# A change to a kernel

A Trainium2 kernel in raw Bass. Each change is traced through the code before it is run; then its result is given, and at the end why.

## The inputs

From the reference program:

~~~python
D_MODEL = 1024
BATCH = 1
SEQ = 256
DEPTH = 1
DEC_BATCH = 8
DEC_SEQ = 8
PAST_LEN = 2048
PAGE_SIZE = 128
N_META = 16
HA_HEADS = 4
HA_DK = 128
HA_DV = 128
HA_QK = HA_HEADS * HA_DK
HA_WIDTH = HA_HEADS * HA_DV
HA_IN = 2 * HA_QK + 2 * HA_WIDTH
HA_CHUNK = 64
HB_HEADS = 8
HB_HEAD = 64
HB_WIDTH = HB_HEADS * HB_HEAD
LORA_W = 64
LORA_A = 64
LORA_G = 128
RWKV_IN = 3 * HB_WIDTH + LORA_W + LORA_A + LORA_G
D_IN = HA_IN + RWKV_IN
MIX_WIDTH = HA_WIDTH + HB_WIDTH
PEER_HEADS = 8
N_KEYS = 128
N_EXPERTS = N_KEYS * N_KEYS
D_KEY = 256
PEER_TOPK = 16
PEER_BLOCK = 256
EPS = 1e-6
GN_EPS = 64e-5
kernel_name = 'hymba_hgrn2_rwkv7_peer_step'
_drawn_inputs = setup_inputs
def setup_inputs(seed: int = 0) -> dict:
    key = jax.random.key(seed)
    ks = iter(jax.random.split(key, 40))
    nrm = lambda shape, scale: scale * jax.random.normal(next(ks), shape, jnp.float32)
    return {
        'x_prompt': nrm((BATCH, SEQ, D_MODEL), 1.0),
        'x_sample': nrm((DEC_BATCH, DEC_SEQ, D_MODEL), 1.0),
        'state_hgrn': nrm((DEPTH, DEC_BATCH, HA_HEADS, HA_DK, HA_DV), 0.5),
        'state_rwkv': nrm((DEPTH, DEC_BATCH, HB_HEADS, HB_HEAD, HB_HEAD), 0.3),
        'state_shift': nrm((DEPTH, DEC_BATCH, RWKV_IN), 1.0),
        'meta_tokens': nrm((N_META, D_MODEL), 1.0),
        'norm1': 1.0 + nrm((DEPTH, D_MODEL), 0.02),
        'w_in': nrm((DEPTH, D_MODEL, D_IN), D_MODEL ** -0.5),
        'lb_theta': nrm((DEPTH + 1, HA_QK), 0.3),
        'hgrn_norm': 1.0 + nrm((DEPTH, HA_WIDTH), 0.02),
        'mu_shift': jax.random.uniform(next(ks), (DEPTH, RWKV_IN), jnp.float32),
        'w0': jax.random.uniform(next(ks), (DEPTH, HB_WIDTH), jnp.float32, -5.0, 0.5),
        'w_w2': nrm((DEPTH, LORA_W, HB_WIDTH), 0.05),
        'a0': nrm((DEPTH, HB_WIDTH), 0.1),
        'a_w2': nrm((DEPTH, LORA_A, HB_WIDTH), 0.05),
        'g_w2': nrm((DEPTH, LORA_G, HB_WIDTH), LORA_G ** -0.5),
        'k_k': 0.85 + nrm((DEPTH, HB_WIDTH), 0.05),
        'k_a': 1.0 + nrm((DEPTH, HB_WIDTH), 0.05),
        'r_k': nrm((DEPTH, HB_WIDTH), 0.1),
        'ln_w': 1.0 + nrm((DEPTH, HB_WIDTH), 0.02),
        'ln_b': nrm((DEPTH, HB_WIDTH), 0.01),
        'w_out': nrm((DEPTH, MIX_WIDTH, D_MODEL), 0.5 * MIX_WIDTH ** -0.5),
        'norm2': 1.0 + nrm((DEPTH, D_MODEL), 0.02),
        'peer_wq': nrm((DEPTH, D_MODEL, PEER_HEADS * D_KEY), D_MODEL ** -0.5),
        'peer_keys': nrm((DEPTH, 2, N_KEYS, D_KEY // 2), (D_KEY // 2) ** -0.5),
        'peer_u': nrm((DEPTH, N_EXPERTS, D_MODEL), D_MODEL ** -0.5),
        'peer_v': nrm((DEPTH, N_EXPERTS, D_MODEL), 0.5),
        'norm_f': 1.0 + nrm((D_MODEL,), 0.02),
    }
def setup_inputs(seed=0):
    import zlib
    import numpy as np
    out = dict(_drawn_inputs(seed))
    spreads = {}
    factors = {'hgrn_norm': 3.094, 'ln_w': 3.539, 'ln_b': 15.288, 'norm_f': 9.692}
    for name, (base, spread) in spreads.items():
        noise = np.random.default_rng([zlib.crc32(name.encode()), seed]).standard_normal(out[name].shape)
        drawn = base * np.exp(spread * noise) if base else spread * noise
        out[name] = jnp.asarray(drawn.astype(out[name].dtype))
    for name, factor in factors.items():
        out[name] = (out[name] * factor).astype(out[name].dtype)
    return out
~~~

## The kernel

This version passes the check below. Parts that the changes do not touch are left out, as marked.

~~~python
from contextlib import ExitStack
import numpy as np
import concourse.bass as bass
from concourse import mybir
ALU = mybir.AluOpType
ACT = mybir.ActivationFunctionType
AX = mybir.AxisListType.X
F32 = mybir.dt.float32
F32R = mybir.dt.float32r
U32 = mybir.dt.uint32
P = 128
D = 1024
KD = D // P
META, SEQ, NS, LS = 16, 256, 8, 8
PROMPT = META + SEQ
SAMP0 = 288
C = SAMP0 + NS * LS
TW = [128, 128, C - 256]
HA, HB, HN = 4, 8, 64
FB = 14
# ... lines 21 to 25 left out
NMASK = 12
(M_ID, M_BU, M_BL, M_EU, M_SU, M_IU, M_TBU, M_TBL, M_TIU, M_HI, M_HO, M_B64) = range(NMASK)
def shape_constants():
# ... lines 29 to 45 left out
    col = np.arange(C)
# ... lines 47 to 60 left out
    misc = np.concatenate([restart, seq9, np.broadcast_to(np.arange(P, dtype=np.float32), (P, P)),
                           np.broadcast_to(pat.reshape(1, 288), (P, 288)), sum_h, sum_r, spread8.reshape(P, 4 * P)], axis=1)
    return m, np.ascontiguousarray(misc.astype(np.float32))
NMISC = C + 9 + P + 288 + 28 + 4 * P
def build_program(nc, inp, out):
    with ExitStack() as whole:
        names = [0]
        def sem(name):
            names[0] += 1
            return whole.enter_context(nc.semaphore(f"{name}_{names[0]}"))
        links = [0]
        dve_chain = sem("dve_chain")
        def linker(eng, s):
            def link(ins):
                links[0] += 1
                ins.then_inc(s, 1)
                eng.wait_ge(s, links[0])
            return link
        class Mem:
            def __init__(self):
                self.ctx = ExitStack()
            def sb(self, name, shape, dt=F32):
                names[0] += 1
                return self.ctx.enter_context(nc.sbuf_tensor(f"{name}_{names[0]}", shape, dt))
            def ps(self, name, shape):
                names[0] += 1
                return self.ctx.enter_context(nc.psum_tensor(f"{name}_{names[0]}", shape, F32))
            def free(self):
                self.ctx.close()
        base = Mem()
        ident = base.sb("identity", [P, P])
        iota = base.sb("iota", [P, P])
# ... lines 93 to 97 left out
        masks = mask_mem.sb("masks", [P, NMASK, P])
        misc = mask_mem.sb("misc", [P, NMISC])
        restart = misc[:, 0:C]
        seq9 = misc[:, C:C + 9]
        pat16 = misc[:, C + 9 + P:C + 9 + P + 144]
        pat8 = misc[:, C + 9 + P + 144:C + 9 + P + 288]
        own = C + 9 + P + 288
# ... lines 105 to 110 stand in the diff
        mix_mem = Mem()
        mixT = mix_mem.sb("mixT", [P, 8, C])
        zb_mem = Mem()
        zbT = zb_mem.sb("zbT", [P, FB, 289 + 9 * NS])
        za_mem = Mem()
        qT = za_mem.sb("qT", [P, HA, C])
        fT = za_mem.sb("fT", [P, HA, C])
        kT = za_mem.sb("kT", [P, HA, C])
# ... lines 119 to 157 stand in the diff
                        act.wait_ge(sq_done, i)
# ... lines 159 to 243 stand in the diff
                        act.activation(sig[:, n % 2, 0], pz[:, bank, 0:C], ACT.Sigmoid).then_inc(z_act, 1)
                    elif kind == "f":
                        act.activation(sig[:, n % 2, 0], pz[:, bank, 0:C], ACT.Sigmoid)
                        act.activation(sig[:, n % 2, 1], pz[:, bank, 0:C], ACT.Sigmoid, scale=-1.0).then_inc(z_act, 1)
                    else:
                        act.activation(zbT[:, i, 1:289], pz[:, bank, 0:288], ACT.Copy)
                        act.activation(zbT[:, i, 289:361].rearrange("p (s l) -> p s l", l=9)[:, :, 1:9],
                                       pz[:, bank, 288:C].rearrange("p (s l) -> p s l", l=8),
                                       ACT.Copy).then_inc(z_act, 1)
# ... lines 253 to 278 stand in the diff
                        dve.tensor_tensor(dst[:, i], pz[:, bank, 0:C], sig[:, n % 2, 0], ALU.mult).then_inc(z_dve, 1)
                    else:
                        dve.tensor_scalar(fT[:, i], sig[:, n % 2, 0], lbt[:, 1, i:i + 1], lbt[:, 0, i:i + 1],
                                          ALU.mult, ALU.add)
                        dve.tensor_scalar(kT[:, i], sig[:, n % 2, 1], lbt[:, 1, i:i + 1], None,
                                          ALU.mult).then_inc(z_dve, 1)
        t2.free()
# ... lines 286 to 311 left out
        with nc.Block() as block:
            @block.gpsimd
            def _(pool):
                pool.memset(prod16[:], 0.0).then_inc(prod_zero, 1)
                pool.memset(prod8[:], 0.0).then_inc(prod_zero, 1)
                pool.memset(suf16[:], 1.0).then_inc(prod_zero, 1)
                pool.memset(suf8[:], 1.0).then_inc(prod_zero, 1)
# ... lines 319 to 402 left out
            def _(act):
                for i in range(3):
                    act.wait_ge(kt_full, i + 1)
                    act.activation(ktok[0:TW[i], i], psK[0:TW[i]], ACT.Copy).then_inc(kt_free, 1)
# ... lines 407 to 409 left out
        s_mem = Mem()
        sts = s_mem.sb("sts", [P, NCH, HA, P])
        sth = s_mem.sb("sth", [P, NS, HA, P])
        stn = s_mem.sb("stn", [P, NS, HA, P])
        vexp = s_mem.sb("vexp", [P, 2, NS, P])
        osq = s_mem.sb("osq", [P, HA, C])
        rsh = s_mem.sb("rsh", [8, 2, 1, C])
# ... lines 417 to 425 stand in the diff
                sp.dma_start(sth[:], inp["state_h"]).then_inc(hs_in, 16)
                sp.wait_ge(st_ready, NCH)
                sp.dma_start(out["hgrn_p"], sts[:, NCH - 1]).then_inc(hst_out, 16)
                sp.wait_ge(st_ready, NCH + 2 * HA)
                sp.dma_start(out["hgrn_s"], stn[:]).then_inc(hst_out, 16)
                sp.wait_ge(hst_out, 32)
            @block.tensor
            def _(pe):
                for c in range(NCH):
                    if c >= 4:
                        pe.wait_ge(kv_free, c - 3)
# ... lines 437 to 475 left out
            def _(pool):
                for h in range(HA):
                    if h >= 2:
                        pool.wait_ge(kv_full, NCH + 2 * (h - 1))
                    pool.tensor_tensor(vexp[0:96, h % 2], vtok[0:96, 2, h:h + 1, :].to_broadcast([96, NS, P]),
                                       seq9[0:96, 0:NS].unsqueeze(2).to_broadcast([96, NS, P]), ALU.mult) \
                        .then_inc(vexp_ready, 1)
            @block.vector
            def _(dve):
                for c in range(NCH):
# ... lines 486 to 494 left out
                    ins.then_inc(st_ready, 1)
                    dve.wait_ge(st_ready, c + 1)
                    dve.sem_inc(kv_free, 1)
                dve.wait_ge(hs_in, 16)
                for h in range(HA):
                    for g in range(2):
                        n = NCH + 2 * h + g
                        dve.wait_ge(kv_full, n + 1)
                        for s in range(4):
                            ins = dve.scalar_tensor_tensor(out=stn[:, 4 * g + s, h], in0=sth[:, 4 * g + s, h],
                                                           scalar=f8[:, h, 4 * g + s:4 * g + s + 1],
                                                           in1=kv[:, n % 4, P * s:P * s + P], op0=ALU.mult, op1=ALU.add)
# ... lines 507 to 520 stand in the diff
            @block.scalar
            def _(act):
                for h in range(HA):
                    act.wait_ge(o_full, h + 1)
                    act.activation(osq[:, h], po[:, h, 0:C], ACT.Square).then_inc(sq_ready, 1)
                act.wait_ge(ms_full, 1)
                act.activation(rsh[0:8, 0, 0], kv[0:8, 0, 0:C], ACT.Sqrt, bias=epsc[0:8, 0:1], scale=1.0 / P) \
                    .then_inc(rt_h, 1)
# ... lines 529 to 569 left out
            def _(sp):
                sp.dma_start(lora[:], inp["lora"].rearrange("p (a f) -> p a f", a=2)).then_inc(lora_in, 16)
                sp.wait_ge(sh_done, 2)
                sp.dma_start(out["shift"], sh_out[:]).then_inc(shout, 16)
                sp.wait_ge(shout, 16)
            @block.gpsimd
            def _(pool):
                pool.memset(ARx[64:128, :, 0::2], 0.0).then_inc(zeroed, 1)
                pool.wait_ge(zeroed, 1)
                pool.memset(ARx[0:64, :, 1::2], 0.0).then_inc(zeroed, 1)
                pool.wait_ge(zeroed, 2)
                pool.memset(bk[:], 0.0).then_inc(zeroed, 1)
                pool.memset(vr[:], 0.0).then_inc(zeroed, 1)
                pool.tensor_copy(sh_out[:, :, 0:1], zbT[:, :, PROMPT:PROMPT + 1]).then_inc(sh_done, 1)
                pool.tensor_copy(sh_out[:, :, 1:1 + NS], samp(zbT)[:, :, :, 8]).then_inc(sh_done, 1)
# ... lines 585 to 669 left out
                    dve.scalar_tensor_tensor(out=zm[:, f, 0:SAMP0], in0=zm[:, f, 0:SAMP0], scalar=col("mu", f),
                                             in1=zbT[:, f, 1:289], op0=ALU.mult, op1=ALU.add)
                    dve.scalar_tensor_tensor(out=zs8(zm)[:, f], in0=zs8(zm)[:, f], scalar=col("mu", f),
                                             in1=samp(zbT)[:, f, :, 1:9], op0=ALU.mult, op1=ALU.add).then_inc(zm_done, 1)
# ... lines 674 to 757 left out
        for i, q, name, _, _, _, who in ops:
# ... lines 759 to 762 left out
        with nc.Block() as block:
            @block.tensor
            def _(pe):
                for i in range(3):
                    w, cs = TW[i], slice(P * i, P * i + TW[i])
                    first = order6.index((i, 0, "N2"))
                    for n in range(NSC):
# ... lines 770 to 775 left out
                        bank = pb6[:, n % 8]
                        if n < 8:
                            j, kind = divmod(n, 2)
# ... lines 779 to 805 left out
            def _(dve):
                dn = 0
                for i in range(3):
# ... lines 809 to 814 left out
                    for n in range(NSC):
                        dve.wait_ge(sc_full, NSC * i + n + 1)
                        bank = pb6[0:w, n % 8, :, 0:w]
                        j, kind = divmod(n, 2)
# ... lines 819 to 877 left out
        with nc.Block() as block:
            @block.sync
            def _(sp):
                sp.dma_start(ss[:], inp["state_r"]).then_inc(rs_in, 16)
                sp.wait_ge(st_done, 5)
                sp.dma_start(out["rwkv_p"], st[:, 0]).then_inc(rst_out, 16)
                sp.wait_ge(ns_free, 4)
                sp.dma_start(out["rwkv_s"], ss[:]).then_inc(rst_out, 16)
            @block.gpsimd
            def _(pool):
                pool.memset(xb[:], 0.0).then_inc(z7, 1)
                pool.memset(ub[:], 0.0).then_inc(z7, 1)
                for h in range(HB):
                    if h >= 2:
                        pool.wait_ge(spread_used, h - 1)
                    pool.tensor_tensor(uv[0:96, h % 2, 1], vr[0:96, 2, hv(h)].unsqueeze(1).to_broadcast([96, 9, HN]),
                                       seq9[0:96].unsqueeze(2).to_broadcast([96, 9, HN]), ALU.mult).then_inc(spread, 1)
# ... lines 895 to 1035 left out
            def _(act):
# ... lines 1037 to 1044 left out
                act.activation(ub[0:96], psU[0:96], ACT.Copy).then_inc(u_ready, 1)
                act.wait_ge(y_full, 5)
                act.activation(yT[:, :, 256:C], psY[:, 0:384].rearrange("p (j t) -> p j t", j=4), ACT.Copy).then_inc(y_taken, 1)
# ... lines 1048 to 1051 left out
        m9 = Mem()
        wo = m9.sb("wo", [P, 8, D])
        x1 = m9.sb("x1", [P, 3, D])
        xn9 = m9.sb("xn9", [P, 3, D])
        rs9 = m9.sb("rs9", [P, 16])
        r8 = m9.sb("r8", [8, 2, C])
        ps9 = Mem()
# ... lines 1059 to 1083 stand in the diff
                    return pe.matmul(pmix[0:TW[i], 2 * i + g], mixT[:, f, P * i:P * i + TW[i]],
                                     wo[:, f, 512 * g:512 * g + 512], start=f == 0, stop=f == 7)
                for j in range(4):
                    if j >= 2:
                        pe.wait_ge(c_ready, j - 1)
# ... lines 1089 to 1095 stand in the diff
                    if f == 0:
                        pe.wait_ge(c_ready, 4)
                        pe.wait_ge(ysq_ready, 4)
                        for j in range(4):
                            ins = pe.matmul(pstat[0:8, 0, 0:C], row_sum_r(j), ysq[:, j], start=j == 0, stop=j == 3)
                        ins.then_inc(var_full, 1)
                    if f == 1:
                        pe.wait_ge(inv_ready, 1)
                        for j in range(4):
                            if j >= 2:
                                pe.wait_ge(y_scaled, j - 1)
                            pe.matmul(pstat[:, j % 2, 0:C], spread8(j), r8[:, 1], start=True, stop=True).then_inc(spread_full, 1)
                def transposes(i):
                    w = TW[i]
                    pe.wait_ge(rn9, i + 1)
                    for n in range(KD * i, KD * i + KD):
                        if n == 0:
                            pe.wait_ge(y_scaled, 4)
                        if n % 4 == 0 and n >= 8:
                            pe.wait_ge(xl_done, n // 4 - 1)
                        ins = pe.transpose(ptr[:, n // 4 % 2, n % 4, 0:w], xn9[0:w, i, P * (n % KD):P * (n % KD) + P],
                                           ident[0:w, 0:w])
                        if n % 4 == 3:
                            ins.then_inc(tr9_full, 1)
                for i in range(3):
                    for f in range(4, 8):
# ... lines 1122 to 1128 stand in the diff
                    if i:
                        transposes(i - 1)
                transposes(2)
            @block.scalar
            def _(act):
                for j in range(4):
                    act.wait_ge(c_ready, j + 1)
                    act.activation(ysq[:, j], yc[:, j], ACT.Square).then_inc(ysq_ready, 1)
                act.wait_ge(var_full, 1)
                act.activation(r8[:, 0], pstat[0:8, 0, 0:C], ACT.Sqrt, bias=epsc[0:8, 1:2], scale=1.0 / HN).then_inc(sd_ready, 1)
                def root(i):
                    w = TW[i]
                    act.wait_ge(x1_ready, i + 1)
# ... lines 1142 to 1145 left out
                def high(i):
                    for n in range(KD * i, KD * i + KD):
                        if n % 4 == 0:
                            act.wait_ge(tr9_full, n // 4 + 1)
                        for a, b, c0 in KEEP[i]:
                            ins = act.activation(xh[:, n % KD, c0:c0 + b - a], ptr[:, n // 4 % 2, n % 4, a:b], ACT.Copy,
                                                 scale=col("norm2", n % KD))
                        if n % 4 == 3:
                            ins.then_inc(xh_done, 1)
# ... lines 1155 to 1158 left out
            def _(dve):
                link = linker(dve, dve_chain)
                for j in range(4):
                    dve.wait_ge(mu_full, j + 1)
                    dve.scalar_tensor_tensor(out=yc[:, j], in0=pstat[:, j % 2, 0:C], scalar=-1.0 / HN, in1=yT[:, j],
                                             op0=ALU.mult, op1=ALU.add).then_inc(c_ready, 1)
                dve.wait_ge(sd_ready, 1)
                dve.reciprocal(r8[:, 1], r8[:, 0]).then_inc(inv_ready, 1)
                for j in range(4):
                    dve.tensor_scalar(yc[:, j], yc[:, j], col("ln_w", j), None, ALU.mult)
                    ins = dve.tensor_scalar(bonusT[:, j], bonusT[:, j], col("ln_b", j), None, ALU.add)
                link(ins)
                for j in range(4):
                    dve.wait_ge(spread_full, j + 1)
                    dve.tensor_tensor(yc[:, j], yc[:, j], pstat[:, j % 2, 0:C], ALU.mult).then_inc(y_scaled, 1)
                dve.wait_ge(y_scaled, 4)
# ... lines 1175 to 1181 stand in the diff
                    dve.tensor_tensor(x1[0:w, i], x1[0:w, i], pmix[0:w, 2 * i:2 * i + 2].rearrange("p a b -> p (a b)"),
                                      ALU.add).then_inc(x1_ready, 1)
                    dve.wait_ge(rt9, i + 1)
                    dve.reciprocal(rs9[0:w, 6 + i:7 + i], rs9[0:w, 3 + i:4 + i]).then_inc(rc9, 1)
                    dve.wait_ge(rc9, i + 1)
                    dve.tensor_scalar(xn9[0:w, i], x1[0:w, i], rs9[0:w, 6 + i:7 + i], None, ALU.mult).then_inc(rn9, 1)
                def low(i):
                    for n in range(KD * i, KD * i + KD):
                        if n % 4 == 0:
                            dve.wait_ge(xh_done, n // 4 + 1)
# ... lines 1192 to 1260 left out
        with nc.Block() as block:
# ... lines 1262 to 1287 left out
            def _(pool):
                pool.memset(hflat[:, CLEAN:DIRTY], 1.0).then_inc(ones_set, 1)
                def low(u, n):
                    pool.wait_ge(t_hi, n)
                    pool.tensor_tensor(wide(lo[u % 4]), raw[u // 2][:, u % 2], wide(hi[u % 4]),
                                       ALU.subtract).then_inc(lo_pool, 1)
# ... lines 1294 to 1302 left out
            def _(act):
                def high(u, landed, n, reuse=True):
                    if u % 2 == 0:
                        act.wait_ge(t_in[u // 2], landed)
                    if reuse:
                        act.wait_ge(t_mm, n - 3)
                    act.activation(wide(hi[u % 4]), raw[u // 2][:, u % 2], ACT.Copy).then_inc(t_hi, 1)
# ... lines 1310 to 1432 left out
            def _(dve):
                link = linker(dve, dve_chain)
                def low(u, n):
                    dve.wait_ge(t_hi, n)
                    dve.tensor_tensor(wide(lo[u % 4]), raw[u // 2][:, u % 2], wide(hi[u % 4]),
                                      ALU.subtract).then_inc(lo_dve, 1)
# ... lines 1439 to 1550 left out
            def _(sp):
                def step(i, first):
                    for u in range(4):
                        if not first:
                            sp.wait_ge(v_lo, 4 * i + (u - 3))
                        src = inp["v"][bass.ds(2 * i + u // 2, 1), :, 512 * (u % 2):512 * (u % 2) + 512]
                        sp.dma_start(raw[u][:], src.rearrange("b p n -> p (b n)")).then_inc(v_in[u], 16)
                step(0, True)
                with sp.Fori(1, STEPS) as i:
                    step(i, False)
# ... lines 1561 to 1604 left out
        ring.free()
        big_mem.free()
        m14 = Mem()
        oT = m14.sb("oT", [P, KD, NT])
        x2 = m14.sb("x2", [P, 3, D])
# ... lines 1610 to 1627 stand in the diff
                    act.activation(oT[:, j], acc[:, j, 0:NT], ACT.Copy).then_inc(o_taken, 1)
                for i, (c0, w) in enumerate(PT):
                    act.wait_ge(y_sum, i + 1)
                    if i:
                        act.wait_ge(sq14d, i)
                    act.activation(sq14[0:w], x2[0:w, i], ACT.Square, accum_out=rs14[0:w, i:i + 1]).then_inc(sq14d, 1)
                    act.wait_ge(sq14d, i + 1)
                    act.activation(rs14[0:w, 3 + i:4 + i], rs14[0:w, i:i + 1], ACT.Sqrt, bias=epsc[0:w, 0:1],
                                   scale=1.0 / D).then_inc(rt14, 1)
            @block.tensor
            def _(pe):
                pe.wait_ge(o_taken, KD)
                for i, (c0, w) in enumerate(PT):
                    for j in range(KD):
                        ins = pe.transpose(acc[0:w, 2 * i + j // 4, P * (j % 4):P * (j % 4) + P], oT[:, j, c0:c0 + w], ident[:])
                    ins.then_inc(y_full14, 1)
# ... lines 1644 to 1650 stand in the diff
                                      ALU.add).then_inc(y_sum, 1)
                for i, (c0, w) in enumerate(PT):
                    dve.wait_ge(rt14, i + 1)
                    link(dve.reciprocal(rs14[0:w, 6 + i:7 + i], rs14[0:w, 3 + i:4 + i]))
                    dve.scalar_tensor_tensor(out=x2[0:w, i], in0=x2[0:w, i], scalar=rs14[0:w, 6 + i:7 + i], in1=nf[0:w],
                                             op0=ALU.mult, op1=ALU.mult).then_inc(y_done, 1)
# ... lines 1657 to 1663 stand in the diff
    FEAT[_name] = NFEAT
    NFEAT += _n
_OUTS = {
    "y": (NT, D),
# ... lines 1668 to 1671 left out
    "shift": (P, FB, 1 + NS),
}
def layout(inputs):
    a = {k: np.asarray(v) for k, v in inputs.items()}
    f32 = np.float32
    rows = np.concatenate([a["meta_tokens"], a["x_prompt"][0], np.zeros((SAMP0 - PROMPT, D), f32),
# ... lines 1678 to 1684 stand in the diff
    wq = a["peer_wq"][0].reshape(KD, P, 16, P).transpose(2, 1, 0, 3)
    out = {
        "x_rows": rows.reshape(3, P, D),
# ... lines 1688 to 1695 stand in the diff
        "lora": np.concatenate([np.concatenate([a["w_w2"][0], a["a_w2"][0]], axis=0), a["g_w2"][0]], axis=1),
        "w_out": a["w_out"][0].reshape(8, P, D).transpose(1, 0, 2),
        "w_q": wq,
        "keysT": a["peer_keys"][0].transpose(2, 0, 1),
        "uT": a["peer_u"][0].reshape(NK, NK, KD, P).transpose(0, 3, 2, 1),
        "v": a["peer_v"][0].reshape(NK, NK, D),
# ... lines 1702 to 1704 left out
def kernel(**inputs):
# ... lines 1706 to 1709 left out
    inp = {k: nc.dram_tensor(f"in_{k}", v.shape, mybir.dt.from_np(v.dtype), kind="ExternalInput").ap()
# ... lines 1711 to 1726 left out
~~~

## The check

Each version is built for the chip and then run in the instruction-level simulator with its race detector on. The run must end, and the outputs must be finite and agree with the reference within bounds. A version can fail by a data race, a semaphore race, a deadlock, NaN or inf, wrong values, a read of memory that it has not written, or a refusal by the build. The simulator fills memory that was never written with NaN and refuses most reads of bytes that still belong to an earlier tile.

## Change 1, to the kernel above

~~~diff
--- before.py
+++ after.py
@@ -105,6 +105,7 @@
         row_sum_h = lambda j: misc[:, own + 6 - 2 * j:own + 14 - 2 * j]
         row_sum_r = lambda j: misc[:, own + 20 - 2 * j:own + 28 - 2 * j]
         spread8 = lambda j: misc[0:8, own + 28 + P * j:own + 28 + P * j + P]
+        rows_in, rows_out = sem("rows_in"), sem("rows_out")
         x1_dram = nc.dram_tensor("x1_scratch", [NT, D], F32).ap()
         def col(name, i=0, n=1):
             return feat[:, FEAT[name] + i:FEAT[name] + i + n]
@@ -119,39 +120,108 @@
         zoT = za_mem.sb("zoT", [P, HA, C])
         vtok = za_mem.sb("vtok", [P, 3, HA, P])
         in_mem = Mem()
-        xnT = in_mem.sb("xnT", [P, KD, C])
-        wslot = in_mem.sb("wslot", [P, 4, KD, P])
-        wzi = in_mem.sb("wzi", [P, KD, 512])
+        xnh = in_mem.sb("xnh", [P, KD, C], F32R)
+        xnl = in_mem.sb("xnl", [P, KD, C], F32R)
+        wraw = in_mem.sb("wraw", [P, 4, D])
+        whi = in_mem.sb("whi", [P, 2, D], F32R)
+        wlo = in_mem.sb("wlo", [P, 2, D], F32R)
         sig = in_mem.sb("sig", [P, 2, 2, C])
         shift0 = in_mem.sb("shift0", [P, FB, NS])
         lbt = in_mem.sb("lbt", [P, 6, HA])
-        t1 = Mem()
-        x = t1.sb("x", [P, 3, D])
-        sq = t1.sb("sq", [P, D])
-        rs = t1.sb("rs", [P, 16])
-        pst = t1.ps("pst", [P, 2, 4, P])
-        x_in, c_in = sem("x_in"), sem("c_in")
-        sq_done, rt_done, rstd_done, xn_done = (sem(n) for n in ("sq", "rt", "rstd", "xn"))
-        tr_full, tr_free = sem("tr_full"), sem("tr_free")
-        const_ready = sem("const_ready")
+        x = in_mem.sb("x", [P, 3, D])
+        norm_row = in_mem.sb("norm_row", [P, D])
+        sq = in_mem.sb("sq", [P, D])
+        rs = in_mem.sb("rs", [P, 16])
+        t2 = Mem()
+        pz = t2.ps("pz", [P, 6, 512])
+        pst = t2.ps("pst", [P, 2, 4, P])
+        tiles = [("q", i) for i in range(4)] + [("f", i) for i in range(4)] + [("o", i) for i in range(4)] + \
+                [("b", i) for i in range(FB)]
+        NF = len(tiles)
+        NZI = 4
+        ITEMS = NZI + NF
+        NBANK = 6
+        w_in_slot = [sem(f"w_in_slot{i}") for i in range(4)]
+        (norm_in, c_in, m_in, sh_in, sq_done, rt_done, rstd_done, xn_done, tr_full, tr_hi, tr_lo, const_ready,
+         w_hi, w_lo, item_done, z_act, z_dve, z_tok, a2, shift_copied) = (sem(n) for n in (
+             "norm_in", "c_in", "m_in", "sh_in", "sq_done", "rt_done", "rstd_done", "xn_done", "tr_full", "tr_hi",
+             "tr_lo", "const_ready", "w_hi", "w_lo", "item_done", "z_act", "z_dve", "z_tok", "a2", "shift_copied"))
         with nc.Block() as block:
             @block.sync
             def _(sp):
-                sp.dma_start(x[:], inp["x_rows"].rearrange("k p d -> p k d")).then_inc(x_in, 16)
-                sp.dma_start(masks[:], inp["masks"]).then_inc(c_in, 16)
-                sp.dma_start(misc[:], inp["misc"]).then_inc(c_in, 16)
+                sp.dma_start(x[:], inp["x_rows"].rearrange("k p d -> p k d")).then_inc(rows_in, 16)
+                sp.dma_start(norm_row[:], inp["norm1"].to_broadcast([P, D])).then_inc(norm_in, 16)
+                sp.dma_start(ident[:], inp["masks"][:, M_ID]).then_inc(c_in, 16)
                 sp.dma_start(feat[:], inp["feat"]).then_inc(c_in, 16)
-                sp.dma_start(ident[:], inp["masks"][:, M_ID]).then_inc(c_in, 16)
-                sp.dma_start(iota[:], inp["misc"][:, C + 9:C + 9 + P]).then_inc(c_in, 16)
+                for n in range(ITEMS):
+                    if n >= 4:
+                        sp.wait_ge(w_lo, n - 3)
+                    sp.dma_start(wraw[:, n % 4], inp["w_in"][n]).then_inc(w_in_slot[n % 4], 16)
+                    if n == 3:
+                        sp.dma_start(shift0[:], inp["shift0"]).then_inc(sh_in, 16)
+                        sp.dma_start(masks[:], inp["masks"]).then_inc(m_in, 16)
+                        sp.dma_start(misc[:], inp["misc"]).then_inc(m_in, 16)
+                        sp.dma_start(iota[:], inp["misc"][:, C + 9:C + 9 + P]).then_inc(m_in, 16)
+                sp.wait_ge(m_in, 48)
             @block.gpsimd
             def _(pool):
                 pool.memset(epsc[:, 0:1], EPS).then_inc(const_ready, 1)
                 pool.memset(epsc[:, 1:2], GN_EPS).then_inc(const_ready, 1)
                 pool.memset(epsc[:, 2:3], 0.0).then_inc(const_ready, 1)
                 pool.memset(zbT[:, :, 0:1], 0.0).then_inc(const_ready, 1)
+            @block.tensor
+            def _(pe):
+                pe.wait_ge(c_in, 32)
+                for n in range(6):
+                    i, g = divmod(n, 2)
+                    if g == 0:
+                        pe.wait_ge(xn_done, i + 1)
+                    if n >= 2:
+                        pe.wait_ge(tr_lo, n - 1)
+                    for j in range(4):
+                        ins = pe.transpose(pst[:, g, j, :], x[:, i, 512 * g + P * j:512 * g + P * j + P], ident[:])
+                    ins.then_inc(tr_full, 1)
+                pe.wait_ge(tr_hi, 6)
+                for m in range(NZI):
+                    pe.wait_ge(w_hi, m + 1)
+                    for a, b in ((xnh, whi), (xnl, whi), (xnh, wlo)):
+                        if m == 0 and a is xnl:
+                            pe.wait_ge(tr_lo, 6)
+                        if b is wlo:
+                            pe.wait_ge(w_lo, m + 1)
+                        for i in range(3):
+                            for k in range(2):
+                                ins = pe.matmul(pz[0:TW[i], i, :], a[:, 2 * m + k, P * i:P * i + TW[i]],
+                                                b[:, m % 2, 512 * k:512 * k + 512], start=m == 0 and b is whi and a is xnh
+                                                and k == 0, stop=m == NZI - 1 and b is wlo and k == 1)
+                    ins.then_inc(item_done, 1)
+                for n in range(NF):
+                    m, bank = NZI + n, (n + 3) % NBANK
+                    if n >= NBANK:
+                        if n - NBANK < 12:
+                            pe.wait_ge(z_dve, n - NBANK + 1)
+                        else:
+                            pe.wait_ge(z_act, n - NBANK + 1)
+                    elif n >= 3:
+                        pe.wait_ge(z_tok, n - 2)
+                    pe.wait_ge(w_hi, m + 1)
+                    for k in range(KD):
+                        for a in (xnh, xnl):
+                            pe.matmul(pz[:, bank, 0:C], whi[:, m % 2, P * k:P * k + P], a[:, k], start=k == 0 and a is xnh,
+                                      stop=False)
+                    pe.wait_ge(w_lo, m + 1)
+                    for k in range(KD):
+                        ins = pe.matmul(pz[:, bank, 0:C], wlo[:, m % 2, P * k:P * k + P], xnh[:, k], start=False,
+                                        stop=k == KD - 1)
+                    ins.then_inc(item_done, 1)
             @block.scalar
             def _(act):
-                act.wait_ge(x_in, 16)
+                def high(m):
+                    act.wait_ge(w_in_slot[m % 4], 16 * (m // 4 + 1))
+                    if m >= 2:
+                        act.wait_ge(item_done, m - 1)
+                    act.activation(whi[:, m % 2], wraw[:, m % 4], ACT.Copy).then_inc(w_hi, 1)
+                act.wait_ge(rows_in, 16)
                 act.wait_ge(const_ready, 4)
                 for i in range(3):
                     if i:
@@ -159,85 +229,24 @@
                     act.activation(sq[:], x[:, i], ACT.Square, accum_out=rs[:, i:i + 1]).then_inc(sq_done, 1)
                 act.wait_ge(sq_done, 3)
                 act.activation(rs[:, 3:6], rs[:, 0:3], ACT.Sqrt, bias=epsc[:, 0:1], scale=1.0 / D).then_inc(rt_done, 1)
-            @block.vector
-            def _(dve):
-                dve.wait_ge(rt_done, 1)
-                dve.reciprocal(rs[:, 6:9], rs[:, 3:6]).then_inc(rstd_done, 1)
-                dve.wait_ge(rstd_done, 1)
-                for i in range(3):
-                    dve.tensor_scalar(x[:, i], x[:, i], rs[:, 6 + i:7 + i], None, ALU.mult).then_inc(xn_done, 1)
-                dve.wait_ge(c_in, 80)
-                for i in range(3):
-                    for j in range(KD):
-                        n = KD * i + j
-                        if n % 4 == 0:
-                            dve.wait_ge(tr_full, n // 4 + 1)
-                        w = TW[i]
-                        ins = dve.tensor_scalar(xnT[:, j, P * i:P * i + w], pst[:, n // 4 % 2, n % 4, 0:w],
-                                                col("norm1", j), None, ALU.mult)
-                        if n % 4 == 3:
-                            ins.then_inc(tr_free, 1)
-            @block.tensor
-            def _(pe):
-                pe.wait_ge(c_in, 80)
-                for n in range(3 * KD):
-                    i, j = divmod(n, KD)
-                    if j == 0:
-                        pe.wait_ge(xn_done, i + 1)
-                    if n % 4 == 0 and n >= 8:
-                        pe.wait_ge(tr_free, n // 4 - 1)
-                    ins = pe.transpose(pst[:, n // 4 % 2, n % 4, :], x[:, i, P * j:P * j + P], ident[:])
-                    if n % 4 == 3:
-                        ins.then_inc(tr_full, 1)
-        t1.free()
-        tiles = [("q", i) for i in range(4)] + [("f", i) for i in range(4)] + [("o", i) for i in range(4)] + \
-                [("b", i) for i in range(FB)]
-        NF = len(tiles)
-        t2 = Mem()
-        pz = t2.ps("pz", [P, 8, 512])
-        w_in_slot = [sem(f"w_in_slot{i}") for i in range(4)]
-        zi_in, sh_in = sem("zi_in"), sem("sh_in")
-        z_full, z_act, z_dve, z_tok, a2, shift_copied = (
-            sem(n) for n in ("z_full", "z_act", "z_dve", "z_tok", "a2", "shift_copied"))
-        with nc.Block() as block:
-            @block.sync
-            def _(sp):
-                sp.dma_start(wzi[:], inp["w_zi"]).then_inc(zi_in, 16)
-                sp.dma_start(shift0[:], inp["shift0"]).then_inc(sh_in, 16)
-                for n in range(NF):
-                    if n >= 4:
-                        sp.wait_ge(z_full, 3 + n - 3)
-                    sp.dma_start(wslot[:, n % 4], inp["w_tiles"][n]).then_inc(w_in_slot[n % 4], 16)
-            @block.tensor
-            def _(pe):
-                pe.wait_ge(zi_in, 16)
-                for i in range(3):
-                    for k in range(KD):
-                        ins = pe.matmul(pz[0:TW[i], i, :], xnT[:, k, P * i:P * i + TW[i]], wzi[:, k, :],
-                                        start=k == 0, stop=k == KD - 1)
-                    ins.then_inc(z_full, 1)
-                for n in range(NF):
-                    bank = (n + 3) % 8
-                    if n >= 5:
-                        m = n - 8
-                        if m < 0:
-                            pe.wait_ge(z_tok, n - 4)
-                        elif m < 12:
-                            pe.wait_ge(z_dve, m + 1)
-                        else:
-                            pe.wait_ge(z_act, m + 1)
-                    pe.wait_ge(w_in_slot[n % 4], 16 * (n // 4 + 1))
-                    for k in range(KD):
-                        ins = pe.matmul(pz[:, bank, 0:C], wslot[:, n % 4, k], xnT[:, k],
-                                        start=k == 0, stop=k == KD - 1)
-                    ins.then_inc(z_full, 1)
-            @block.scalar
-            def _(act):
                 act.wait_ge(a2, 1)
                 act.activation(lbt[:, 2:4], lbt[:, 0:2], ACT.Exp).then_inc(a2, 1)
-                for n, (kind, i) in enumerate(tiles):
-                    bank = (n + 3) % 8
-                    act.wait_ge(z_full, 4 + n)
+                high(0)
+                for n in range(6):
+                    i, g = divmod(n, 2)
+                    act.wait_ge(tr_full, n + 1)
+                    act.activation(xnh[:, 4 * g:4 * g + 4, P * i:P * i + TW[i]], pst[:, g, :, 0:TW[i]],
+                                   ACT.Copy).then_inc(tr_hi, 1)
+                high(1)
+                for m in range(2, ITEMS + 2):
+                    if m < ITEMS:
+                        high(m)
+                    n = m - 2 - NZI
+                    if n < 0:
+                        continue
+                    kind, i = tiles[n]
+                    bank = (n + 3) % NBANK
+                    act.wait_ge(item_done, NZI + n + 1)
                     if kind in "qfo" and n >= 2:
                         act.wait_ge(z_dve, n - 1)
                     if kind in "qo":
@@ -253,26 +262,53 @@
             @block.vector
             def _(dve):
                 link = linker(dve, dve_chain)
+                def low(m):
+                    dve.wait_ge(w_hi, m + 1)
+                    if m >= 2:
+                        dve.wait_ge(item_done, m - 1)
+                    dve.tensor_tensor(wlo[:, m % 2], wraw[:, m % 4], whi[:, m % 2], ALU.subtract).then_inc(w_lo, 1)
+                dve.wait_ge(c_in, 32)
                 th0, th1 = col("theta0", 0, 4), col("theta1", 0, 4)
                 link(dve.tensor_tensor(lbt[:, 0], th0, th1, ALU.max))
                 dve.tensor_tensor(lbt[:, 1], th0, lbt[:, 0], ALU.subtract)
                 link(dve.tensor_tensor(lbt[:, 2], th1, lbt[:, 0], ALU.subtract))
                 link(dve.tensor_copy(lbt[:, 0], lbt[:, 1]))
                 dve.tensor_copy(lbt[:, 1], lbt[:, 2]).then_inc(a2, 1)
-                dve.wait_ge(sh_in, 16)
-                dve.tensor_copy(zbT[:, :, 289:361].rearrange("p f (s l) -> p f s l", l=9)[:, :, :, 0],
-                                shift0[:]).then_inc(shift_copied, 1)
+                dve.wait_ge(rt_done, 1)
+                dve.reciprocal(rs[:, 6:9], rs[:, 3:6]).then_inc(rstd_done, 1)
+                dve.wait_ge(rstd_done, 1)
+                dve.wait_ge(norm_in, 16)
+                for i in range(3):
+                    dve.scalar_tensor_tensor(out=x[:, i], in0=x[:, i], scalar=rs[:, 6 + i:7 + i], in1=norm_row[:],
+                                             op0=ALU.mult, op1=ALU.mult).then_inc(xn_done, 1)
+                for n in range(6):
+                    i, g = divmod(n, 2)
+                    dve.wait_ge(tr_hi, n + 1)
+                    dve.tensor_tensor(xnl[:, 4 * g:4 * g + 4, P * i:P * i + TW[i]], pst[:, g, :, 0:TW[i]],
+                                      xnh[:, 4 * g:4 * g + 4, P * i:P * i + TW[i]], ALU.subtract).then_inc(tr_lo, 1)
+                low(0)
+                low(1)
                 dve.wait_ge(a2, 2)
                 link(dve.tensor_tensor(lbt[:, 4], lbt[:, 2], lbt[:, 3], ALU.add))
                 link(dve.reciprocal(lbt[:, 5], lbt[:, 4]))
                 link(dve.tensor_tensor(lbt[:, 0], lbt[:, 2], lbt[:, 5], ALU.mult))
                 link(dve.tensor_scalar(lbt[:, 1], lbt[:, 0], -1.0, 1.0, ALU.mult, ALU.add))
-                for i in range(3):
-                    dve.wait_ge(z_full, i + 1)
-                    dve.tensor_copy(vtok[0:TW[i], i], pz[0:TW[i], i, :].rearrange("p (h e) -> p h e", e=P)) \
-                        .then_inc(z_tok, 1)
-                for n, (kind, i) in enumerate(tiles[:12]):
-                    bank = (n + 3) % 8
+                dve.wait_ge(sh_in, 16)
+                dve.tensor_copy(zbT[:, :, 289:361].rearrange("p f (s l) -> p f s l", l=9)[:, :, :, 0],
+                                shift0[:]).then_inc(shift_copied, 1)
+                for m in range(2, ITEMS + 2):
+                    if m < ITEMS:
+                        low(m)
+                    n = m - 2 - NZI
+                    if n == -1:
+                        dve.wait_ge(item_done, NZI)
+                        for i in range(3):
+                            dve.tensor_copy(vtok[0:TW[i], i], pz[0:TW[i], i, :].rearrange("p (h e) -> p h e", e=P)) \
+                                .then_inc(z_tok, 1)
+                    if not 0 <= n < 12:
+                        continue
+                    kind, i = tiles[n]
+                    bank = (n + 3) % NBANK
                     dve.wait_ge(z_act, n + 1)
                     if kind in "qo":
                         dst = qT if kind == "q" else zoT
@@ -417,9 +453,9 @@
         ps4 = Mem()
         kv = ps4.ps("kv", [P, 4, 512])
         po = ps4.ps("po", [P, HA, 512])
-        hs_in, vexp_ready, kv_full, kv_free, st_ready, o_full, sq_ready, ms_full, rt_h, inv_made, hst_out, inv_full = (
+        hs_in, vexp_ready, kv_full, kv_free, st_ready, o_full, sq_ready, ms_full, rt_h, inv_made, gated, hst_out, inv_full = (
             sem(n) for n in ("hs_in", "vexp_ready", "kv_full", "kv_free", "st_ready", "o_full",
-                             "sq_ready", "ms_full", "rt_h", "inv_made", "hst_out", "inv_full"))
+                             "sq_ready", "ms_full", "rt_h", "inv_made", "gated", "hst_out", "inv_full"))
         with nc.Block() as block:
             @block.sync
             def _(sp):
@@ -507,14 +543,13 @@
                         ins.then_inc(st_ready, 1)
                         dve.wait_ge(st_ready, n + 1)
                         dve.sem_inc(kv_free, 1)
-                link = linker(dve, dve_chain)
+                for h in range(HA):
+                    dve.wait_ge(sq_ready, h + 1)
+                    dve.scalar_tensor_tensor(out=zoT[:, h], in0=po[:, h, 0:C], scalar=col("hgrn_norm", h),
+                                             in1=zoT[:, h], op0=ALU.mult, op1=ALU.mult).then_inc(gated, 1)
                 dve.wait_ge(rt_h, 1)
                 dve.reciprocal(rsh[0:8, 1, 0], rsh[0:8, 0, 0]).then_inc(inv_made, 1)
-                for h in range(HA):
-                    dve.wait_ge(o_full, h + 1)
-                    ins = dve.scalar_tensor_tensor(out=zoT[:, h], in0=po[:, h, 0:C], scalar=col("hgrn_norm", h),
-                                                   in1=zoT[:, h], op0=ALU.mult, op1=ALU.mult)
-                link(ins)
+                dve.wait_ge(gated, HA)
                 for h in range(HA):
                     dve.wait_ge(inv_full, h + 1)
                     dve.tensor_tensor(mixT[:, h], zoT[:, h], kv[:, h, 0:C], ALU.mult)
@@ -1059,25 +1094,24 @@
         pmix = ps9.ps("pmix", [P, 6, 512])
         ptr = ps9.ps("ptr", [P, 2, 4, P])
         pstat = ptr[:].rearrange("p a b c -> p a (b c)")
-        wo_in = [sem(f"wo_in{g}") for g in range(4)]
-        (mu_full, c_ready, ysq_ready, var_full, sd_ready, mix_ready, x1_in, mix_full, x1_ready, sq9d, rt9, rc9, rn9,
-         tr9_full, xh_done, xl_done, x1_saved, inv_ready, y_scaled, spread_full) = (sem(n) for n in (
-             "mu_full", "c_ready", "ysq_ready", "var_full", "sd_ready", "mix_ready", "x1_in", "mix_full", "x1_ready",
-             "sq9d", "rt9", "rc9", "rn9", "tr9_full", "xh_done", "xl_done", "x1_saved",
-             "inv_ready", "y_scaled", "spread_full"))
+        wo_in = [16 * (len(range(g, ITEMS, 4)) + 1) for g in range(4)]
+        (mu_full, c_ready, ysq_ready, var_full, sd_ready, mix_ready, mix_full, x1_ready, sq9d, rt9, rc9, rn9,
+         tr9_full, xh_done, xl_done, inv_ready, y_scaled, spread_full) = (sem(n) for n in (
+             "mu_full", "c_ready", "ysq_ready", "var_full", "sd_ready", "mix_ready", "mix_full", "x1_ready",
+             "sq9d", "rt9", "rc9", "rn9", "tr9_full", "xh_done", "xl_done", "inv_ready", "y_scaled", "spread_full"))
         KEEP = [[(META, P, 0)], [(0, P, P - META)], [(0, 16, 240), (32, 96, 256)]]
         with nc.Block() as block:
             @block.sync
             def _(sp):
                 sp.wait_ge(rst_out, 32)
                 for g in range(4):
-                    sp.dma_start(wo[:, 2 * g:2 * g + 2], inp["w_out"][:, 2 * g:2 * g + 2]).then_inc(wo_in[g], 16)
-                sp.dma_start(x1[:], inp["x_rows"].rearrange("k p d -> p k d")).then_inc(x1_in, 16)
+                    sp.dma_start(wo[:, 2 * g:2 * g + 2], inp["w_out"][:, 2 * g:2 * g + 2]).then_inc(w_in_slot[g], 16)
+                sp.dma_start(x1[:], inp["x_rows"].rearrange("k p d -> p k d")).then_inc(rows_in, 16)
                 for i in range(3):
                     sp.wait_ge(x1_ready, i + 1)
                     for a, b, c0 in KEEP[i]:
-                        sp.dma_start(x1_dram[c0:c0 + b - a], x1[a:b, i]).then_inc(x1_saved, 16)
-                sp.wait_ge(x1_saved, 64)
+                        sp.dma_start(x1_dram[c0:c0 + b - a], x1[a:b, i]).then_inc(rows_out, 16)
+                sp.wait_ge(rows_out, 64)
             @block.tensor
             def _(pe):
                 def product(i, g, f):
@@ -1089,7 +1123,7 @@
                     pe.matmul(pstat[:, j % 2, 0:C], masks[:, M_B64], yT[:, j], start=True, stop=True).then_inc(mu_full, 1)
                 for f in range(4):
                     if f % 2 == 0:
-                        pe.wait_ge(wo_in[f // 2], 16)
+                        pe.wait_ge(w_in_slot[f // 2], wo_in[f // 2])
                     for i in range(3):
                         for g in range(2):
                             product(i, g, f)
@@ -1122,7 +1156,7 @@
                         if i == 0:
                             pe.wait_ge(mix_ready, f - 3)
                             if f % 2 == 0:
-                                pe.wait_ge(wo_in[f // 2], 16)
+                                pe.wait_ge(w_in_slot[f // 2], wo_in[f // 2])
                         for g in range(2):
                             ins = product(i, g, f)
                     ins.then_inc(mix_full, 1)
@@ -1175,7 +1209,7 @@
                 link(dve.tensor_tensor(yc[:], yc[:], bonusT[:], ALU.add))
                 for j in range(4):
                     dve.tensor_tensor(mixT[:, 4 + j], yc[:, j], gT[:, j], ALU.mult).then_inc(mix_ready, 1)
-                dve.wait_ge(x1_in, 16)
+                dve.wait_ge(rows_in, 32)
                 def add_and_scale(i):
                     w = TW[i]
                     dve.wait_ge(mix_full, i + 1)
@@ -1610,18 +1644,18 @@
         nf = m14.sb("nf", [P, D])
         sq14 = m14.sb("sq14", [P, D])
         rs14 = m14.sb("rs14", [P, 16])
-        x2_in, o_taken, y_full14, y_sum, sq14d, rt14, y_done, y_out = (
-            sem(n) for n in ("x2_in", "o_taken", "y_full14", "y_sum", "sq14d", "rt14", "y_done", "y_out"))
+        o_taken, y_full14, y_sum, sq14d, rt14, y_done = (
+            sem(n) for n in ("o_taken", "y_full14", "y_sum", "sq14d", "rt14", "y_done"))
         with nc.Block() as block:
             @block.sync
             def _(sp):
                 for i, (c0, w) in enumerate(PT):
-                    sp.dma_start(x2[0:w, i], x1_dram[c0:c0 + w]).then_inc(x2_in, 16)
-                sp.dma_start(nf[:], inp["norm_f"].to_broadcast([P, D])).then_inc(x2_in, 16)
+                    sp.dma_start(x2[0:w, i], x1_dram[c0:c0 + w]).then_inc(rows_in, 16)
+                sp.dma_start(nf[:], inp["norm_f"].to_broadcast([P, D])).then_inc(rows_in, 16)
                 for i, (c0, w) in enumerate(PT):
                     sp.wait_ge(y_done, i + 1)
-                    sp.dma_start(out["y"][c0:c0 + w], x2[0:w, i]).then_inc(y_out, 16)
-                sp.wait_ge(y_out, 48)
+                    sp.dma_start(out["y"][c0:c0 + w], x2[0:w, i]).then_inc(rows_out, 16)
+                sp.wait_ge(rows_out, 64 + 48)
             @block.scalar
             def _(act):
                 for j in range(KD):
@@ -1644,7 +1678,7 @@
             @block.vector
             def _(dve):
                 link = linker(dve, dve_chain)
-                dve.wait_ge(x2_in, 64)
+                dve.wait_ge(rows_in, 96)
                 for i, (c0, w) in enumerate(PT):
                     dve.wait_ge(y_full14, i + 1)
                     dve.tensor_tensor(x2[0:w, i], x2[0:w, i], acc[0:w, 2 * i:2 * i + 2].rearrange("p a b -> p (a b)"),
@@ -1657,7 +1691,7 @@
         ps13.free()
         m14.free()
         base.free()
-_LAYOUT = [("norm1", 8), ("norm2", 8), ("theta0", 4), ("theta1", 4), ("hgrn_norm", 4), ("mu", FB), ("w0", 4),
+_LAYOUT = [("norm2", 8), ("theta0", 4), ("theta1", 4), ("hgrn_norm", 4), ("mu", FB), ("w0", 4),
            ("a0", 4), ("k_k", 4), ("k_a", 4), ("r_k", 4), ("ln_w", 4), ("ln_b", 4)]
 FEAT, NFEAT = {}, 0
 for _name, _n in _LAYOUT:
@@ -1678,7 +1712,7 @@
                            a["x_sample"].reshape(-1, D), np.zeros((3 * P - C, D), f32)])
     w_in = a["w_in"][0].reshape(KD, P, 30, P).transpose(2, 1, 0, 3)
     cols = lambda v: v.reshape(-1, P).T
-    parts = {"norm1": a["norm1"][0], "norm2": a["norm2"][0], "theta0": a["lb_theta"][0], "theta1": a["lb_theta"][1],
+    parts = {"norm2": a["norm2"][0], "theta0": a["lb_theta"][0], "theta1": a["lb_theta"][1],
              "hgrn_norm": a["hgrn_norm"][0], "mu": a["mu_shift"][0], "w0": a["w0"][0], "a0": a["a0"][0],
              "k_k": a["k_k"][0], "k_a": a["k_a"][0], "r_k": a["r_k"][0], "ln_w": a["ln_w"][0], "ln_b": a["ln_b"][0]}
     masks, misc = shape_constants()
@@ -1688,8 +1722,9 @@
         "masks": masks,
         "misc": misc,
         "feat": np.concatenate([cols(parts[n]) for n, _ in _LAYOUT], axis=1),
-        "w_zi": a["w_in"][0][:, 1024:1536].reshape(KD, P, 512).transpose(1, 0, 2),
-        "w_tiles": np.concatenate([w_in[0:8], w_in[12:16], w_in[16:30]]),
+        "norm1": a["norm1"].reshape(1, D),
+        "w_in": np.concatenate([a["w_in"][0][:, 1024:1536].reshape(4, 2, P, 512).transpose(0, 2, 1, 3).reshape(4, P, D),
+                                w_in[0:8].reshape(8, P, D), w_in[12:30].reshape(18, P, D)]),
         "shift0": a["state_shift"][0].reshape(NS, FB, P).transpose(2, 1, 0),
         "state_h": a["state_hgrn"][0].transpose(2, 0, 1, 3),
         "state_r": a["state_rwkv"][0].reshape(NS, 4, 2, HN, HN).transpose(2, 4, 1, 0, 3).reshape(P, 4, NS, HN),
~~~

### Trace

1. The diff in order.
   - It adds `rows_in` and `rows_out`, taken once for the whole program.
   - The two input blocks become one. `in_mem` now holds `xnh`, `xnl`, `wraw`, `whi`, `wlo`, `x`, `norm_row`, `sq`, `rs`. PSUM is `pz` (6 banks) and `pst` (2 banks), with new semaphores for both.
   - Scalar and vector streams interleave `high`/`low` splits with the epilogues.
   - HGRN gets `gated`, and the gating moves before the reciprocal.
   - The output projection reuses `w_in_slot`, `rows_in`, `rows_out`; the last block reuses the rows semaphores.
   - The layout drops the `norm1` feature column and adds `norm1` and `w_in` inputs.

2. Space. PSUM is `[P, 6, 512]` at 6 banks plus `[P, 2, 4, P]` at 2, which is 8 of 8. In SBUF, C = 352. `in_mem` takes 22528 + 16384 + 16384 + 5632 + 448 + 96 + 12288 + 4096 + 4096 + 64 = 82016 bytes. The printed tensors below it (masks, misc, mixT, zbT, four za tensors, vtok) add about 72 KB. The sum, near 155 KB, is far from the roughly 208 KiB the Trainium skill's SBUF page leaves usable.

3. Constants. The sync queue puts `ident` and `feat` on `c_in`, total 32, and both PE and DVE wait for 32, the full sum. Masks, misc and iota go to `m_in`, and sync waits for 48 before the block ends. Can anything in the block read masks or misc? The printed streams use only `ident`, `feat` and `epsc`, so no.

4. Norm. ACT waits `rows_in` 16, when only the x load has incremented it. `rt_done` follows `sq_done` 3, so DVE may overwrite `x` after every square has read it. `norm_in` 16 precedes the scaling. Padding rows are zero and the root has EPS, so they stay finite.

5. Transposes, n = 0..5, bank g = n % 2. At n = 2 PE waits `tr_lo` 1. DVE's subtraction 0 waited for `tr_hi` 1, so both readers of bank 0 are finished. At n = 5 PE waits `tr_lo` 4, subtraction 3, also bank 1. ACT and DVE never share a bank: DVE reads n after `tr_hi` n+1, and ACT's next visit to that bank needs a transpose that waits on DVE. Columns 128, 128, 96 fill all 352 of `xnh` and `xnl`. PE waits `tr_hi` 6, then `tr_lo` 6 before its first `xnl` use.

6. Weight ring. DMA n = 4 waits `w_lo` 1, so low(0) has read slot 0; low(0) waited for `w_hi` 1, so ACT has read it too. DMA 29 waits `w_lo` 26, low(25), slot 1. Could two DMAs on one slot semaphore mix? DMA 4 starts after high(0), which consumed 16, so no. The Trainium skill's DMA page warns about two in flight on one semaphore; here there is never more than one per slot.

7. Split buffers. high(m) waits `item_done` m-1, so item m-2 is complete. That item itself needed `w_lo` m-1, hence DVE's read of `whi[m % 2]` is over. low(m) has the same wait for `wlo`.

8. Value path of zi. The layout reshapes to (4, 2, P, 512) and transposes to m, p, k, col, so `b[:, m % 2, 512 * k:...]` holds feature rows (2m+k)·128+p. `a[:, 2 * m + k]` is the same chunk. `start` is true once per bank at m=0, `xnh`, k=0, and `stop` falls on m=3, `wlo`, k=1. Three groups are open at once, but in banks 0, 1, 2, so no start clears another's bits.

9. Tiles. 4 + 8 + 18 = 30 rows match ITEMS = 4 + 26. Tiles 0:8 then 12:30 reproduce the old order. A row is p, k, col, matching `P * k`. The product order is hi·hi, lo·hi, hi·lo, one start at k=0 with `xnh`. Hi and lo use F32R outputs of an ACT copy and a DVE subtraction, both from legal memories.

10. Bank reuse. n = 0, 1, 2 take 3, 4, 5. n = 3, 4, 5 take 0, 1, 2 and wait `z_tok` 1, 2, 3. n = 6 takes bank 3 and waits `z_dve` 1, the end of tile 0; n = 17 waits `z_dve` 12; n = 18 takes bank 3 and waits `z_act` 13, tile 12, a b tile read only by ACT. n = 25 waits `z_act` 20, tile 19, same bank 4. All close.

11. Does the interleave lock? ACT at m = 5 issues high(5), needing `item_done` 4; item 3 needs only w_hi/w_lo 4, issued at m = 3. DVE at m = 5 does low(5), then waits `item_done` 4, then writes vtok. At m = 6 ACT waits `item_done` 5 for tile 0; item 4 needs `w_lo` 5, already issued. DVE's `z_act` 1 comes from the same ACT trip. PE's n = 6 (m = 10) needs `z_dve` 1 from trip 6, four trips earlier. In the last trips m = 30, 31, tiles 24 and 25 need items 28 and 29, whose splits were issued by trip 29. Startup: DVE increments `a2` before waiting `rt_done`, and ACT raises `rt_done` before waiting `a2`. No cycle appears.

12. `sig`: ACT at tile n waits `z_dve` n-1, so tile n-2 has released `sig[:, n % 2]`. Pool's memset of zbT column 0, DVE's shift columns and ACT's columns touch disjoint bytes.

13. HGRN. DVE now reads `po[:, h]` after `sq_ready` h+1, so ACT's square of that bank, and behind it PE's product, is complete. `gated` 4 orders the zoT writes before the product with `kv`. The dropped `link` in this block has no later printed use there. ACT's root depends on PE and squares, not on gating, so no loop forms.

14. Shared counts. Item DMAs per slot are 8, 8, 7, 7, so `wo_in` is 144, 144, 128, 128, each one w_out load above a value fully consumed in the first block. `rows_in`: 16, then 32, then 32 + 64 = 96, waited in full. `rows_out`: four KEEP stores give 64, then 112 = 64 + 48. Block ends separate the phases. Semaphores: +5 at input, +1 `gated`, -6 and -2 later, a net fall.

15. Layout. NFEAT is computed from `_LAYOUT`, and the printed user of `col("norm1", ...)` is removed. `norm1` has shape (1, D) and is broadcast the way `norm_f` is. Whether left-out lines reuse a new name such as ITEMS cannot be checked.

16. Weighing. No fault has been met. The riskiest new access is PE's write into the six-bank ring at the change from DVE to ACT release; `pe.wait_ge(z_act, n - NBANK + 1)` closes it, giving 13 at n = 18. Residual risk is F32R split precision, which keeps both cross terms and drops only lo·lo. The forecast is a pass.

Verdict before the run: it passes the check (chance of passing: 87 in 100).

### Result

The version passed the check.

## Why change 1 passed

A near version failed with a data race:

~~~text
PsumBankConflict: PSUM bank conflict (core 0): Activation READ(po_88) and the earlier DVE READ(po_88) both use PSUM bank 4, partitions 0-31, and nothing orders them: the earlier instruction is DVE instruction #228 and engine Activation is only synchronized with DVE instructions through #211.
[cut]
~~~

From that version to this one:

~~~diff
--- before.py
+++ after.py
@@ -545,5 +545,5 @@
                         dve.sem_inc(kv_free, 1)
                 for h in range(HA):
-                    dve.wait_ge(o_full, h + 1)
+                    dve.wait_ge(sq_ready, h + 1)
                     dve.scalar_tensor_tensor(out=zoT[:, h], in0=po[:, h, 0:C], scalar=col("hgrn_norm", h),
                                              in1=zoT[:, h], op0=ALU.mult, op1=ALU.mult).then_inc(gated, 1)
@@ -1099,6 +1099,5 @@
          tr9_full, xh_done, xl_done, inv_ready, y_scaled, spread_full) = (sem(n) for n in (
              "mu_full", "c_ready", "ysq_ready", "var_full", "sd_ready", "mix_ready", "mix_full", "x1_ready",
-             "sq9d", "rt9", "rc9", "rn9", "tr9_full", "xh_done", "xl_done",
-             "inv_ready", "y_scaled", "spread_full"))
+             "sq9d", "rt9", "rc9", "rn9", "tr9_full", "xh_done", "xl_done", "inv_ready", "y_scaled", "spread_full"))
         KEEP = [[(META, P, 0)], [(0, P, P - META)], [(0, 16, 240), (32, 96, 256)]]
         with nc.Block() as block:
~~~

The easiest place to break was the moved HGRN gating. ACT squares `po[:, h, 0:C]` after `act.wait_ge(o_full, h + 1)`. DVE reads the same `po[:, h, 0:C]` for the gating. In the kernel before the change, `dve.wait_ge(rt_h, 1)` stood ahead of the gating, and the root that raises `rt_h` comes after all the squares in ACT's stream. The change moves the gating ahead of that wait. It is kept right by `dve.wait_ge(sq_ready, h + 1)`, which the square of head h increments on completion.

The near version had `dve.wait_ge(o_full, h + 1)` there. Both engines could then read one bank as soon as PE finished. Its message names Activation READ and DVE READ of `po_88`, bank 4, partitions 0-31, with nothing ordering them. `kv` takes four banks and `po` four, so bank 4 is likely head 0. The other differing lines only rewrap a string list.

The rule comes from the message and agrees with the Trainium skill's PSUM page: two engines may not touch one bank and quadrant at once, two reads included. That page measured ScalarE-read with VectorE-read raising the error on a chip. The near kernel on a chip: not run.

The trace in hindsight. The forecast was right. Step 13 decided it: it placed DVE's read of `po[:, h]` after `sq_ready` h+1 and so after ACT's square of that bank. Step 16 chose the `pz` ring as the riskiest access, but the near version's fault lay in the gating. The recount agrees on 82016 bytes, banks 3 and 4 at n = 18 and 25, 144/144/128/128, 96, and 64 + 48. The pass settles, for the simulator, step 15's doubt about left-out lines reusing names and step 16's about F32R precision.

To carry over. When a PSUM read is moved ahead of a wait, check whether that wait also kept it apart from another engine's read of the same bank; a wait on the producing matmul alone leaves two readers unordered.
